# Two-layer trunk with latent attention, cross-attention, gated FFN and gated recurrence

A Trainium2 kernel in Tile, and a series of changes to it. Each change is traced through the code, then its result is given.

The kernel keeps 512 tokens as eight [128, 512] feature tiles in SBUF and runs an attention-and-pooling layer, a gated linear recurrence layer, two cross-attentions and two FFNs. The fp32 operands of the projections, scores and value products are split into a rounded part and a remainder, and each such product takes three matmuls accumulated in one PSUM bank, most of them through `mm3`. ScalarE and VectorE evacuate the banks, GpSimd takes SBUF elementwise work, and weights stream by DMA into the `wraw` ring and are split into the `whi` and `wlo` rings. Activation pairs alternate between the tags `act0` and `act1`, sixteen slots each. Data dependencies and slot releases order everything, since the code writes no semaphore itself.

## The inputs

The reference program's inputs, by name, type and shape:

~~~text
x: float32 [1, 512, 1024]
mem: float32 [1, 256, 1024]
positions: int32 [1, 512]
ev_norm: float32 [1, 1024]
ev_w_in: float32 [1, 1024, 928]
ev_pool_w: float32 [1, 4, 128, 128]
ev_pool_scale: float32 [1, 512]
ev_q_norm: float32 [1, 256]
ev_w_q_up: float32 [1, 256, 768]
ev_kv_norm: float32 [1, 128]
ev_w_kv_up: float32 [1, 128, 1024]
ev_w_out: float32 [1, 1024, 1024]
od_norm: float32 [1, 1024]
od_w_in: float32 [1, 1024, 2048]
od_conv_w: float32 [1, 4, 1024]
od_conv_b: float32 [1, 1024]
od_w_rgate: float32 [1, 4, 256, 256]
od_b_rgate: float32 [1, 1024]
od_w_igate: float32 [1, 4, 256, 256]
od_b_igate: float32 [1, 1024]
od_lambda: float32 [1, 1024]
od_w_out: float32 [1, 1024, 1024]
xa_norm_x: float32 [2, 1024]
xa_norm_mem: float32 [2, 1024]
xa_w_q: float32 [2, 1024, 1024]
xa_w_kv: float32 [2, 1024, 2048]
xa_w_o: float32 [2, 1024, 1024]
ffn_norm: float32 [2, 1024]
ffn_w_gate_up: float32 [2, 1024, 5632]
ffn_w_down: float32 [2, 2816, 1024]
final_norm: float32 [1024]
~~~

## The kernel

This version passes the check below.

~~~python
import math
from contextlib import ExitStack
import concourse.bass as bass
import concourse.tile as tile
from concourse import mybir
from concourse.masks import make_causal_mask, make_identity
from concourse._compat import with_exitstack
F32 = mybir.dt.float32
F32R = mybir.dt.float32r
BF16 = mybir.dt.bfloat16
I32 = mybir.dt.int32
AF = mybir.ActivationFunctionType
ALU = mybir.AluOpType
AX = mybir.AxisListType
PSUM = bass.MemoryType.PSUM
P = 128
T = 512
D = 1024
KD = D // P
NT = T // P
MEM = 256
NMT = MEM // P
HEADS = 8
QKD = 96
NOPE = 64
ROPE = 32
VD = 64
XHEADS = 4
XHD = 256
DFF = 2816
NF = DFF // P
FFN_PARTS = (8, 8, 6)
WARM = 12
EPS = 1e-6
PADW = 16
WINDOWS = (2, 4, 8, 16)
BANKS = {"mm": 2, "att": 2, "s": 2, "tr": 2}
VEC = {}
_off = 0
for _n, _w in (
    ("ev_norm", 8), ("ev_pool_scale", 4), ("ev_q_norm", 2), ("ev_kv_norm", 1),
    ("od_norm", 8), ("od_conv_w", 32), ("od_conv_b", 8), ("od_b_rgate", 8),
    ("od_b_igate", 8), ("od_lambda", 8), ("xa_norm_x", 16), ("xa_norm_mem", 16),
    ("ffn_norm", 16), ("final_norm", 8),
):
    VEC[_n] = _off
    _off += _w
NVEC = _off
CONST_INVF = 0
CONST_HALFPI = 1
CONST_CNT = 2
NCONST = CONST_CNT + len(WINDOWS) * PADW
TWO_PI_1 = 6.28125
TWO_PI_2 = 0.0019350051879882812
TWO_PI_3 = 3.019813448190689e-07
TWO_PI_4 = 1.0253376606378076e-11
class Weights:
    def __init__(self, kern, ap, name, parts=None, low=None):
        self.kern, self.ap, self.name = kern, ap, name
        self.low = low or kern.nc.vector
        self.pools = parts or (kern.wraw, kern.whi, kern.wlo)
        self.n, _, self.F = ap.shape
        self.group = max(1, 1024 // self.F)
        self.raw = {}
        self.parts = {}
    def get(self, i):
        if i in self.parts:
            return self.parts[i]
        k, nc, F = self.kern, self.kern.nc, self.F
        g = i // self.group
        if g not in self.raw:
            lo = g * self.group
            cnt = min(self.group, self.n - lo)
            raw = self.pools[0].tile([P, self.group, F], F32, name=f"{self.name}_raw{g}", tag="wraw")
            nc.sync.dma_start(raw[:, :cnt, :], self.ap[lo:lo + cnt].rearrange("n p f -> p n f"))
            self.raw[g] = raw
        src = self.raw[g][:, i % self.group, :]
        hi = self.pools[1].tile([P, F], F32R, name=f"{self.name}_h{i}", tag="whi")
        lo = self.pools[2].tile([P, F], F32R, name=f"{self.name}_l{i}", tag="wlo")
        nc.scalar.copy(hi, src)
        self.low.tensor_sub(lo, src, hi[:, :].bitcast(F32))
        self.parts[i] = (hi, lo)
        return hi, lo
class Trunk:
    def __init__(self, ctx, tc, ins, out):
        self.ctx, self.tc, self.nc, self.ins, self.out = ctx, tc, tc.nc, ins, out
        pool = lambda name, bufs=1, **kw: ctx.enter_context(tc.tile_pool(name=name, bufs=bufs, **kw))
        self.cst = pool("cst")
        self.xp = pool("xp")
        self.kfp = pool("kfp")
        self.wraw = pool("wraw", 2)
        self.whi = pool("whi", 3)
        self.wlo = pool("wlo", 3)
        self.inp = pool("inp", 4)
        self.actp = pool("act", 16)
        self.tp = pool("tmp", 2)
        self.rp = pool("rp", 1)
        self.sm = pool("sm", 12)
        self.psum = pool("psum", 2, space=PSUM)
        self.uid = 0
        self.flip = 0
    def nm(self, s):
        self.uid += 1
        return f"{s}_{self.uid}"
    def pair(self, side, n=T):
        return tuple(self.actp.tile([P, n], F32R, name=self.nm(f"act{side}"), tag=f"act{side}") for _ in range(2))
    def tmp(self, tag="t0", n=T, dt=F32):
        return self.tp.tile([P, n], dt, name=self.nm(tag), tag=tag)
    def small(self, n=4, tag="sm", bufs=12):
        return self.sm.tile([P, n], F32, name=self.nm(tag), tag=tag, bufs=bufs)
    def bank(self, tag="mm"):
        if tag == "any":
            self.flip ^= 1
            tag = ("mm", "att")[self.flip]
        return self.psum.tile([P, T], F32, name=self.nm(tag), tag=tag, bufs=BANKS[tag])
    def vec(self, name, c=0, n=1):
        o = VEC[name] + c
        return self.vecs[:, o:o + n]
    def split(self, src, hi, lo, scale=None):
        nc = self.nc
        if scale is None:
            nc.scalar.copy(hi, src)
            nc.vector.tensor_sub(lo, src, hi.bitcast(F32))
        else:
            nc.scalar.activation(hi, src, AF.Copy, scale=scale)
            nc.vector.scalar_tensor_tensor(lo, src, scale, hi.bitcast(F32), op0=ALU.mult, op1=ALU.subtract)
    def mm3(self, out, terms):
        nc = self.nc
        last = len(terms) - 1
        for i, (wh, wl, xh, xl) in enumerate(terms):
            nc.tensor.matmul(out, wh, xh, start=i == 0, stop=False)
            nc.tensor.matmul(out, wh, xl, start=False, stop=False)
            nc.tensor.matmul(out, wl, xh, start=False, stop=i == last)
    def rstd_cols(self, *sums, inner=None, bank="tr"):
        nc = self.nc
        ps = self.bank(bank)
        n = sum(s[2] for s in sums)
        v, y, w, r = (self.small(8) for _ in range(4))
        o = 0
        for ssq, dim, nt, _ in sums:
            terms = ssq if isinstance(ssq, tuple) else (ssq,)
            for t in range(nt):
                for i, a in enumerate(terms):
                    nc.tensor.matmul(ps[:, o + t:o + t + 1], a[:, t * P:(t + 1) * P], self.ones[:, 0:1],
                                     start=i == 0, stop=i == len(terms) - 1)
            o += nt
        o = 0
        if inner is not None:
            sq = self.small(8)
            nc.vector.tensor_mul(sq[:, :inner.shape[-1]], inner, inner)
        for _, dim, nt, _ in sums:
            if inner is None:
                nc.vector.tensor_scalar(v[:, o:o + nt], ps[:, o:o + nt], 1.0 / dim, EPS, op0=ALU.mult, op1=ALU.add)
            else:
                nc.vector.scalar_tensor_tensor(v[:, o:o + nt], ps[:, o:o + nt], 1.0 / dim, sq[:, :nt],
                                               op0=ALU.mult, op1=ALU.mult)
            o += nt
        if inner is not None:
            nc.vector.tensor_scalar(v[:, :n], v[:, :n], EPS, None, op0=ALU.add)
        nc.gpsimd.tensor_tensor(y[:, :n], v[:, :n], self.mhalf[:, :n], op=ALU.pow)
        nc.vector.tensor_mul(w[:, :n], y[:, :n], y[:, :n])
        nc.vector.tensor_mul(w[:, :n], w[:, :n], v[:, :n])
        nc.vector.tensor_scalar(w[:, :n], w[:, :n], -0.5, 1.5, op0=ALU.mult, op1=ALU.add)
        nc.vector.tensor_mul(r[:, :n], y[:, :n], w[:, :n])
        res, o = [], 0
        for _, _, nt, scale in sums:
            if inner is not None:
                nc.vector.scalar_tensor_tensor(r[:, o:o + nt], r[:, o:o + nt], scale or 1.0, inner,
                                               op0=ALU.mult, op1=ALU.mult)
            elif scale is not None:
                nc.vector.tensor_scalar(r[:, o:o + nt], r[:, o:o + nt], scale, None, op0=ALU.mult)
            res.append(r[:, o:o + nt])
            o += nt
        return res
    def bcast(self, cols, nt=NT, bank="tr"):
        nc = self.nc
        diag = self.tmp("t2", nt * P)
        for t in range(nt):
            nc.vector.tensor_scalar(diag[:, t * P:(t + 1) * P], self.ident, cols[:, t:t + 1], None, op0=ALU.mult)
        ps = self.bank(bank)
        nc.tensor.matmul(ps[:, :nt * P], self.ones, diag[:, :nt * P], start=True, stop=True)
        return ps
    def norm_row(self, ssq, dim):
        ps = self.bcast(self.rstd_cols((ssq, dim, NT, None))[0])
        R = self.rp.tile([P, T], F32, name=self.nm("R"), tag="R")
        self.nc.scalar.copy(R, ps)
        return R
    def add_square(self, ssq, src, first):
        nc = self.nc
        n = src.shape[-1]
        if first:
            nc.scalar.activation(ssq[:, :n], src, AF.Square)
        else:
            sq = self.tmp("t2", n)
            nc.scalar.activation(sq[:, :n], src, AF.Square)
            nc.gpsimd.tensor_add(ssq[:, :n], ssq[:, :n], sq[:, :n])
    def new_ssq(self):
        return self.rp.tile([P, T], F32, name=self.nm("ssq"), tag="ssq")
    def next_norm(self, side, gain, off):
        return {"side": side, "gain": gain, "off": off, "ssq": self.new_ssq(), "xg": []}
    def feed(self, nxt, m, x=None):
        x = self.x[m] if x is None else x
        if nxt["gain"] is not None:
            h, l = self.pair(nxt["side"])
            self.split(x, h, l, scale=self.vec(nxt["gain"], nxt["off"] + m))
            nxt["xg"].append((h, l))
        self.add_square(nxt["ssq"], x, m == 0)
    def linear(self, W, blk, xs, off=0, bank="mm"):
        h, l = W.get(blk)
        ps = self.bank(bank)
        self.mm3(ps, [(h[:, off + k * P:off + (k + 1) * P], l[:, off + k * P:off + (k + 1) * P], xh, xl)
                      for k, (xh, xl) in enumerate(xs)])
        return ps
    def residual(self, m, ps, nxt=None, src=None):
        self.nc.vector.tensor_add(self.x[m], ps, self.x[m] if src is None else src)
        if nxt is not None:
            self.feed(nxt, m)
    def out_proj(self, W, ys, nxt, base=0, bank="mm", first=False):
        for m in range(KD):
            src = self.load_x(m) if first else None
            self.residual(m, self.linear(W, base + m, ys, bank=bank), nxt, src)
    def setup(self):
        nc, ins = self.nc, self.ins
        c = self.cst
        self.vecs = c.tile([P, NVEC], F32, name="vecs", tag="vecs")
        nc.scalar.dma_start(self.vecs, ins["vecs"])
        self.ones = c.tile([P, P], F32, name="ones", tag="ones")
        nc.gpsimd.memset(self.ones, 1.0)
        warm = self.bank("tr")
        for _ in range(WARM):
            nc.tensor.matmul(warm[:, :P], self.ones, self.ones, start=True, stop=True)
        self.Rmem = None
        nxt = self.next_norm(0, "ev_norm", 0)
        self.Win = Weights(self, ins["ev_w_in"], "evin")
        for m in range(KD):
            xt = self.actp.tile([P, T], F32, name=self.nm("xin"), tag="act1")
            nc.sync.dma_start(xt, ins["xT"][m * P:(m + 1) * P, :])
            self.feed(nxt, m, xt)
            if m in (0, 2, 4, 6):
                self.Win.get(m // 2)
        self.ident = c.tile([P, P], F32, name="ident", tag="ident")
        make_identity(nc, self.ident)
        self.mhalf = c.tile([P, 8], F32, name="mhalf", tag="mhalf")
        nc.gpsimd.memset(self.mhalf, -0.5)
        self.identb = c.tile([P, P], BF16, name="identb", tag="identb")
        make_identity(nc, self.identb)
        self.maskb = c.tile([P, P], BF16, name="maskb", tag="maskb")
        make_causal_mask(nc, self.maskb, mask_val=-1e30)
        self.kc = c.tile([P, NCONST], F32, name="kc", tag="kc")
        nc.scalar.dma_start(self.kc, ins["consts"])
        return nxt
    def load_x(self, m):
        xt = self.inp.tile([P, T + PADW], F32, name=self.nm("xin"), tag="in")[:, :T]
        self.nc.sync.dma_start(xt, self.ins["xT"][m * P:(m + 1) * P, :])
        return xt
    def mem_load(self, keys):
        if keys:
            self.keys = self.kfp.tile([P, KD, MEM], F32, name=self.nm("keys"), tag="keys")
            tiles = [self.keys[:, m:m + 2, :] for m in range(0, KD, 2)]
        else:
            tiles = [self.inp.tile([P, 2, MEM], F32, name=self.nm("mem"), tag="in") for _ in range(KD // 2)]
        for i, t in enumerate(tiles):
            self.nc.sync.dma_start(t, self.ins["memT"][i * 2 * P:(i + 1) * 2 * P, :].rearrange("(m p) t -> p m t", p=P))
        return [t[:, i, :] for t in tiles for i in range(2)]
    def mem_gained(self, layer, pool, tag, keys=True):
        nc = self.nc
        mem = self.mem_load(keys)
        mg = pool.tile([P, 2, KD, MEM], F32R, name=self.nm("mg"), tag=tag)
        if self.Rmem is None:
            ssq = self.new_ssq()
            for m in range(KD):
                self.add_square(ssq, mem[m], m == 0)
            ps = self.bcast(self.rstd_cols((ssq, D, NMT, None), bank="mm")[0], NMT, bank="mm")
            self.Rmem = self.cst.tile([P, MEM], F32, name="Rmem", tag="Rmem")
            nc.scalar.copy(self.Rmem, ps[:, :MEM])
        res = []
        for m in range(KD):
            nc.gpsimd.tensor_mul(mem[m], mem[m], self.Rmem)
            self.split(mem[m], mg[:, 0, m, :], mg[:, 1, m, :], scale=self.vec("xa_norm_mem", layer * KD + m))
            res.append((mg[:, 0, m, :], mg[:, 1, m, :]))
        return res
    def mem_keys(self, layer, mg, m0, m1, low=None):
        if m0 == 0:
            self.Wk = Weights(self, self.ins["xa_w_k"], f"xk{layer}", low=low)
        Wk = self.Wk
        for m in range(m0, m1):
            wh, wl = Wk.get(layer * KD + m)
            ps = self.bank("mm")
            self.mm3(ps[:, :MEM], [(wh[:, k * P:(k + 1) * P], wl[:, k * P:(k + 1) * P], *mg[k]) for k in range(KD)])
            self.nc.scalar.copy(self.keys[:, m, :], ps[:, :MEM])
    def rope_table(self, pool, C):
        nc, v = self.nc, self.nc.vector
        CH = P // (ROPE // 2)
        W = T // CH
        nc.gpsimd.memset(C[:NOPE, :], 1.0)
        def tl(name, dt=F32):
            return pool.tile([P, W], dt, name=name, tag=name)
        pi, r, q, qh, ql, tail = tl("rp_i", I32), tl("rp_r"), tl("rp_q"), tl("rp_h", F32R), tl("rp_l"), tl("rp_t")
        nc.scalar.dma_start(pi, self.ins["pos_chunks"])
        v.tensor_copy(r, pi)
        v.tensor_scalar(r, r, self.kc[:, CONST_INVF:CONST_INVF + 1], None, op0=ALU.mult)
        def sub(dst, mult, piece):
            v.scalar_tensor_tensor(dst, mult, -piece, dst, op0=ALU.mult, op1=ALU.add)
        inv = 1.0 / (2.0 * math.pi)
        big = 1.5 * 2.0 ** 33
        v.tensor_scalar(q, r, inv, big, op0=ALU.mult, op1=ALU.add)
        v.tensor_scalar(q, q, big, None, op0=ALU.subtract)
        v.tensor_copy(qh, q)
        qhf = qh[:, :].bitcast(F32)
        v.tensor_sub(ql, q, qhf)
        sub(r, qhf, TWO_PI_1)
        sub(r, ql, TWO_PI_1)
        sub(r, qhf, TWO_PI_2)
        sub(r, ql, TWO_PI_2)
        v.tensor_scalar(tail, qhf, -TWO_PI_3, None, op0=ALU.mult)
        sub(tail, ql, TWO_PI_3)
        sub(tail, q, TWO_PI_4)
        big = 1.5 * 2.0 ** 23
        v.tensor_scalar(q, r, inv, big, op0=ALU.mult, op1=ALU.add)
        v.tensor_scalar(q, q, big, None, op0=ALU.subtract)
        sub(r, q, TWO_PI_1)
        sub(r, q, TWO_PI_2)
        sub(tail, q, TWO_PI_3)
        sub(tail, q, TWO_PI_4)
        v.tensor_add(r, r, tail)
        lim = 3.1415925
        v.tensor_scalar(r, r, lim, -lim, op0=ALU.min, op1=ALU.max)
        cos, sin, neg = tl("rp_c"), tl("rp_s"), tl("rp_n")
        nc.scalar.activation(q, r, AF.Abs)
        nc.scalar.activation(cos, q, AF.Sin, scale=-1.0, bias=self.kc[:, CONST_HALFPI:CONST_HALFPI + 1])
        nc.scalar.activation(sin, r, AF.Sin)
        nc.scalar.activation(neg, r, AF.Sin, scale=-1.0)
        for i, src in enumerate((cos, cos, neg, sin)):
            dst = C[NOPE + i * 16:NOPE + (i + 1) * 16, :]
            nc.scalar.dma_start(dst.rearrange("f (c t) -> f c t", c=CH), src[:, :])
    def even(self, nrm, nxt_spec):
        nc, ins, tc = self.nc, self.ins, self.tc
        xg, YS = nrm["xg"], nrm["side"]
        QS = 1 - YS
        Win = self.Win
        with ExitStack() as ctx:
            pool = ctx.enter_context(tc.tile_pool(name="ev", bufs=1))
            def ptile(name, n=T, dt=F32R):
                return pool.tile([P, n], dt, name=name, tag=name)
            C = ptile("ropeC", dt=F32)
            with tc.tile_pool(name="rope", bufs=1) as rope:
                self.rope_table(rope, C)
            pt = ctx.enter_context(tc.tile_pool(name="evpt", bufs=2))
            wsm = [ctx.enter_context(tc.tile_pool(name=f"evw{i}", bufs=1)) for i in "rhl"]
            z = [self.linear(Win, m, xg, bank="any") for m in range(4)]
            rx, = self.rstd_cols((nrm["ssq"], D, NT, None))
            R = self.rp.tile([P, T], F32, name=self.nm("R"), tag="R")
            nc.scalar.copy(R, self.bcast(rx))
            sq = [self.tmp(t) for t in ("t0", "t0", "t1")]
            cq = []
            for m in range(2):
                nc.scalar.activation(sq[m], z[m], AF.Square)
                h, l = ptile(f"cqh{m}"), ptile(f"cql{m}")
                self.split(z[m], h, l, scale=self.vec("ev_q_norm", m))
                cq.append((h, l))
            nc.scalar.activation(sq[2], z[2], AF.Square)
            rq, rk = self.rstd_cols(((sq[0], sq[1]), 256, NT, QKD ** -0.5), (sq[2], P, NT, None), inner=rx)
            Rk = self.tmp("t1")
            nc.scalar.copy(Rk, self.bcast(rk))
            ck = self.tmp("t0")
            nc.vector.scalar_tensor_tensor(ck, z[2], self.vec("ev_kv_norm"), Rk, op0=ALU.mult, op1=ALU.mult)
            ckh, ckl = ptile("ckh"), ptile("ckl")
            self.split(ck, ckh, ckl)
            cs, sw, rr = slice(NOPE, NOPE + ROPE), slice(NOPE + ROPE, P), slice(NOPE, P)
            kr = self.tmp("t0")
            nc.vector.tensor_mul(kr[rr], z[3][rr], R[rr])
            ta, tb = self.tmp("t1"), self.tmp("t1")
            nc.vector.tensor_mul(ta[rr], kr[rr], C[rr])
            nc.vector.tensor_mul(tb[cs], kr[sw], C[sw])
            nc.vector.tensor_mul(tb[sw], kr[cs], C[cs])
            nc.vector.tensor_add(ta[rr], ta[rr], tb[rr])
            qst = [[self.pair(QS) for _ in range(2)] for _ in range(2)]
            kst = [[self.pair(QS) for _ in range(2)] for _ in range(2)]
            krh, krl = kst[0][0]
            self.split(ta[rr], krh[rr], krl[rr])
            for kh, kl in (kst[0][1], *kst[1]):
                nc.scalar.copy(kh[rr], krh[rr].bitcast(F32))
                nc.vector.tensor_copy(kl[rr], krl[rr])
            CQ = C
            nc.vector.tensor_mul(CQ, self.bcast(rq), C)
            def u_tile(g):
                ps = self.linear(Win, 4 + g, xg)
                u = self.inp.tile([P, T + PADW], F32, name=self.nm("pu"), tag="in")
                nc.gpsimd.memset(u[:, :PADW], 0.0)
                nc.vector.tensor_mul(u[:, PADW:], ps, R)
                return u
            def pool_tile(g, u):
                s, start = u, 0
                for e in range(g + 1):
                    w = 1 << e
                    d = self.tmp("t1", T + PADW)
                    a = start + w
                    nc.gpsimd.tensor_add(d[:, a:], s[:, a:], s[:, a - w:T + PADW - w])
                    s, start = d, a
                hd = self.small(PADW, "hd", 2)
                o = CONST_CNT + g * PADW
                nc.vector.tensor_mul(hd, s[:, PADW:2 * PADW], self.kc[:, o:o + PADW])
                pooled = s[:, PADW:]
                nc.vector.scalar_tensor_tensor(pooled, pooled, 1.0 / WINDOWS[g], u[:, PADW:],
                                               op0=ALU.mult, op1=ALU.subtract)
                nc.vector.tensor_sub(pooled[:, :PADW], hd, u[:, PADW:2 * PADW])
                ph, pl = (pt.tile([P, T], F32R, name=self.nm("pp"), tag=f"pp{i}", bufs=1) for i in "hl")
                self.split(pooled, ph, pl)
                ps = self.bank("mm")
                o = slice(g * P, (g + 1) * P)
                self.mm3(ps, [(wph[:, o], wpl[:, o], ph, pl)])
                y = self.pair(YS)
                self.split(ps, *y, scale=self.vec("ev_pool_scale", g))
                y_pool.append(y)
            Wqkv = Weights(self, ins["ev_qkv"], "evqkv", wsm)
            KO, VO = 4 * P, 5 * P
            def q_head(h, wh, wl):
                o = (h % 2) * 2 * P
                ps = self.bank("att")
                self.mm3(ps, [(wh[:, o + k * P:o + (k + 1) * P], wl[:, o + k * P:o + (k + 1) * P], *cq[k])
                              for k in range(2)])
                t = self.tmp("t0")
                nc.vector.tensor_mul(t, ps, CQ)
                qh, ql = qst[h // 2 % 2][h % 2]
                nc.scalar.copy(qh, t)
                nc.gpsimd.tensor_sub(ql, t, qh[:, :].bitcast(F32))
                return qh, ql
            def k_pair(p, wh, wl):
                ps = self.bank("att")
                self.mm3(ps, [(wh[:, KO:KO + P], wl[:, KO:KO + P], ckh, ckl)])
                for i, (kh, kl) in enumerate(kst[p % 2]):
                    self.split(ps[i * NOPE:(i + 1) * NOPE], kh[:NOPE], kl[:NOPE])
                return kst[p % 2]
            def v_pair(wh, wl):
                ps = self.bank("att")
                for t in range(NT):
                    ts = slice(t * P, (t + 1) * P)
                    self.mm3(ps[:, ts], [(ckh[:, ts], ckl[:, ts], wh[:, VO:VO + P], wl[:, VO:VO + P])])
                h = pt.tile([P, T], F32R, name=self.nm("vh"), tag="vh", bufs=1)
                l = pt.tile([P, T], F32R, name=self.nm("vl"), tag="vl", bufs=1)
                self.split(ps, h, l)
                return h, l
            def attend(h, q, k, v, yh, yl):
                qh, ql = q
                kh, kl = k
                pr = [pt.tile([P, (i + 1) * P], F32, name=self.nm("pr"), tag=f"pr{i}", bufs=1 if i == 2 else 2) for i in range(NT)]
                for grp in ((0, 1), (2,), (3,)):
                    s = self.bank("s")
                    reg = {}
                    o = 0
                    for i in grp:
                        n = (i + 1) * P
                        qs = slice(i * P, n)
                        r = s[:, o:o + n]
                        nc.tensor.matmul(r, qh[:, qs], kh[:, :n], start=True, stop=False)
                        nc.tensor.matmul(r, qh[:, qs], kl[:, :n], start=False, stop=False)
                        nc.tensor.matmul(r, ql[:, qs], kh[:, :n], start=False, stop=False)
                        nc.tensor.matmul(s[:, o + n - P:o + n], self.identb, self.maskb, start=False, stop=True)
                        reg[i] = r
                        o += n
                    for i in grp:
                        self.softmax_row(reg[i], pr[i])
                tiles = {}
                for grp in ((0,), (1,), (2, 3)):
                    tr = self.bank("tr")
                    pos, o = {}, 0
                    for j in grp:
                        pos[j] = o
                        for i in range(j, NT):
                            nc.tensor.transpose(tr[:, o:o + P], pr[i][:, j * P:(j + 1) * P], self.ident)
                            o += P
                    b = 2 if grp == (0,) else 1
                    th = pt.tile([P, o], F32R, name=self.nm("pth"), tag=f"pth{grp[0]}", bufs=b)
                    tl = pt.tile([P, o], F32R, name=self.nm("ptl"), tag=f"ptl{grp[0]}", bufs=b)
                    self.split(tr[:, :o], th, tl)
                    for j in grp:
                        sl = slice(pos[j], pos[j] + T - j * P)
                        tiles[j] = th[:, sl], tl[:, sl]
                ps = self.bank("att")
                vh, vl = v
                for j in range(NT):
                    vs = slice(j * P, (j + 1) * P)
                    o = ps[:, j * P:]
                    th, tl = tiles[j]
                    nc.tensor.matmul(o, vh[:, vs], th, start=j == 0, stop=False)
                    nc.tensor.matmul(o, vh[:, vs], tl, start=False, stop=False)
                    nc.tensor.matmul(o, vl[:, vs], th, start=False, stop=j == NT - 1)
                rs = slice((h % 2) * VD, (h % 2 + 1) * VD)
                self.split(ps[rs], yh[rs], yl[rs])
            y_att = []
            def qkv_pair(p):
                wh, wl = Wqkv.get(p)
                q = [q_head(2 * p + i, wh, wl) for i in range(2)]
                return q, k_pair(p, wh, wl), (wh, wl)
            def att_pair(p, q, k, v):
                y = self.pair(YS)
                for i in range(2):
                    attend(2 * p + i, q[i], k[i], v, *y)
                y_att.append(y)
            us = [u_tile(g) for g in range(4)]
            y_pool = []
            wph, wpl = Weights(self, ins["ev_pool"], "evp").get(0)
            qkv = qkv_pair(0)
            for p in range(HEADS // 2):
                q, k, w = qkv
                v = v_pair(*w)
                qkv = qkv_pair(p + 1) if p + 1 < HEADS // 2 else None
                att_pair(p, q, k, v)
                if p == 0:
                    mg = self.mem_gained(0, self.xp, "x")
                else:
                    self.mem_keys(0, mg, 2 * p - 2, 2 * p, nc.gpsimd)
                pool_tile(p, us[p])
            self.mem_keys(0, mg, 6, KD)
            nxt = self.next_norm(QS, *nxt_spec)
            xall = self.xp.tile([P, KD, T], F32, name="x", tag="x")
            self.x = [xall[:, m, :] for m in range(KD)]
            self.out_proj(Weights(self, ins["ev_w_out"], "evout"), y_pool + y_att, nxt, first=True)
        return nxt
    def softmax_row(self, s, pr):
        nc = self.nc
        mx, sm, rc = self.small(1, "sx"), self.small(1, "sx"), self.small(1, "sx")
        nc.vector.reduce_max(mx, s, axis=AX.X, negate=True)
        nc.scalar.activation(pr, s, AF.Exp, bias=mx, scale=1.0, accum_out=sm)
        nc.vector.reciprocal(rc, sm)
        nc.gpsimd.tensor_scalar(pr, pr, rc, 0.0, op0=ALU.mult, op1=ALU.add)
    def cross(self, layer, nrm, nxt_spec, mg=None):
        nc, ins, tc = self.nc, self.ins, self.tc
        xg, OS = nrm["xg"], nrm["side"]
        QS = 1 - OS
        with ExitStack() as ctx:
            kvp = ctx.enter_context(tc.tile_pool(name=f"xkv{layer}", bufs=1))
            if mg is None:
                mg = self.mem_gained(layer, kvp, "mg", keys=False)
            Wv = Weights(self, ins["xa_w_v"], f"xv{layer}")
            Wq = Weights(self, ins["xa_w_q"], f"xq{layer}")
            Wo = Weights(self, ins["xa_w_o"], f"xo{layer}")
            def k_tile(m):
                h = kvp.tile([P, MEM], F32R, name=self.nm("kh"), tag=f"kh{m}")
                l = kvp.tile([P, MEM], F32R, name=self.nm("kl"), tag=f"kl{m}")
                self.split(self.keys[:, m, :], h, l)
                return h, l
            def v_half(half):
                banks = [self.bank("mm"), self.bank("att")]
                for kp in range(KD // 2):
                    wh, wl = Wv.get((layer * 2 + half) * (KD // 2) + kp)
                    for k2 in range(2):
                        k = 2 * kp + k2
                        ws = slice(k2 * T, (k2 + 1) * T)
                        for t in range(NMT):
                            ts = slice(t * P, (t + 1) * P)
                            a, b = mg[k]
                            nc.tensor.matmul(banks[t], a[:, ts], wh[:, ws], start=k == 0, stop=False)
                            nc.tensor.matmul(banks[t], a[:, ts], wl[:, ws], start=False, stop=False)
                            nc.tensor.matmul(banks[t], b[:, ts], wh[:, ws], start=False, stop=k == KD - 1)
                res = []
                for t in range(NMT):
                    h = kvp.tile([P, T], F32R, name=self.nm("vh"), tag=f"vh{half}{t}")
                    l = kvp.tile([P, T], F32R, name=self.nm("vl"), tag=f"vl{half}{t}")
                    self.split(banks[t], h, l)
                    res.append((h, l))
                return res
            def q_tile(m):
                ps = self.linear(Wq, layer * KD + m, xg)
                h, l = self.pair(QS)
                self.split(ps, h, l)
                return h, l
            def scores(hd):
                prs = []
                for half in range(NT // 2):
                    s = self.bank("s")
                    pr = kvp.tile([P, T], F32, name=self.nm("xpr"), tag="xpr", bufs=4)
                    for i in range(2):
                        t = 2 * half + i
                        ts = slice(t * P, (t + 1) * P)
                        self.mm3(s[:, i * MEM:(i + 1) * MEM],
                                 [(qs[2 * hd + d][0][:, ts], qs[2 * hd + d][1][:, ts], *kt[2 * hd + d])
                                  for d in range(2)])
                    mx, sm, rc = self.small(2, "sx"), self.small(2, "sx"), self.small(2, "sx")
                    s3 = s.rearrange("p (a b) -> p a b", a=2)
                    nc.vector.reduce_max(mx, s3, axis=AX.X, negate=True)
                    nc.vector.tensor_mul(mx, mx, sc[:, 2 * half:2 * half + 2])
                    for i in range(2):
                        t = 2 * half + i
                        sl = slice(i * MEM, (i + 1) * MEM)
                        nc.scalar.activation(pr[:, sl], s[:, sl], AF.Exp, scale=sc[:, t:t + 1],
                                             bias=mx[:, i:i + 1], accum_out=sm[:, i:i + 1])
                    nc.vector.reciprocal(rc, sm)
                    for i in range(2):
                        sl = slice(i * MEM, (i + 1) * MEM)
                        nc.gpsimd.tensor_scalar(pr[:, sl], pr[:, sl], rc[:, i:i + 1], 0.0, op0=ALU.mult, op1=ALU.add)
                    prs.append(pr)
                return prs
            def transposed(prs):
                res = []
                for j in range(NMT):
                    tr = self.bank("tr")
                    for t in range(NT):
                        o = (t % 2) * MEM + j * P
                        nc.tensor.transpose(tr[:, t * P:(t + 1) * P], prs[t // 2][:, o:o + P], self.ident)
                    h, l = self.pair(QS)
                    self.split(tr, h, l)
                    res.append((h, l))
                return res
            def values(hd, pT):
                for d in range(2):
                    half, c0 = divmod(hd * XHD + d * P, T)
                    ps = self.bank("att")
                    self.mm3(ps, [(vv[half][j][0][:, c0:c0 + P], vv[half][j][1][:, c0:c0 + P], *pT[j])
                                  for j in range(NMT)])
                    h, l = self.pair(OS)
                    self.split(ps, h, l)
                    o.append((h, l))
            sc = self.rstd_cols((nrm["ssq"], D, NT, XHD ** -0.5))[0]
            qs, kt, vv, o, prs = [], [], [], [], []
            for hd in range(XHEADS):
                for m in (2 * hd, 2 * hd + 1):
                    qs.append(q_tile(m))
                    kt.append(k_tile(m))
                prs.append(scores(hd))
            for hd in range(XHEADS):
                if hd % 2 == 0:
                    vv.append(v_half(hd // 2))
                values(hd, transposed(prs[hd]))
            nxt = self.next_norm(QS, *nxt_spec)
            self.out_proj(Wo, o, nxt, base=layer * KD)
        return nxt
    def ffn(self, layer, nrm, nxt_spec):
        nc, ins = self.nc, self.ins
        xg, side = nrm["xg"], nrm["side"]
        if nxt_spec is None:
            tail = lambda name, bufs: self.ctx.enter_context(self.tc.tile_pool(name=name, bufs=bufs))
            self.tail_pools = [tail("tailh", KD), tail("taill", KD)]
            self.outp = tail("out", 1)
        Wg = Weights(self, ins["ffn_gu"], f"gu{layer}")
        R = None
        nxt = None
        f0 = 0
        for pi, nf in enumerate(FFN_PARTS):
            last = nxt_spec is None and pi == len(FFN_PARTS) - 1
            parts = [self.wraw] + self.tail_pools if last else None
            Wd = Weights(self, ins[f"ffn_down{pi}"], f"dn{layer}_{pi}", parts)
            hs = []
            for f in range(f0, f0 + nf):
                pg = self.linear(Wg, (layer * NF + f) * 2, xg, bank="mm")
                pu = self.linear(Wg, (layer * NF + f) * 2 + 1, xg, bank="att")
                if R is None:
                    R = self.norm_row(nrm["ssq"], D)
                t = self.tmp("t0")
                nc.vector.tensor_mul(t, pg, R)
                nc.scalar.activation(t, t, AF.Silu)
                u = self.tmp("t1")
                nc.vector.tensor_mul(u, pu, R)
                nc.gpsimd.tensor_mul(u, u, t)
                h, l = self.pair(1 - side)
                self.split(u, h, l)
                hs.append((h, l))
            f0 += nf
            if last:
                self.tail(Wd, hs, layer * KD)
                break
            if f0 == NF:
                nxt = self.next_norm(side, *nxt_spec)
            self.out_proj(Wd, hs, nxt, base=layer * KD, bank="any")
        return nxt
    def odd(self, nrm, nxt_spec):
        nc, ins, tc = self.nc, self.ins, self.tc
        xg, side = nrm["xg"], nrm["side"]
        other = 1 - side
        Win = Weights(self, ins["od_w_in"], "odin")
        Wg = Weights(self, ins["od_gates"], "odg")
        Wo = Weights(self, ins["od_w_out"], "odout")
        with ExitStack() as ctx:
            pool = ctx.enter_context(tc.tile_pool(name="od", bufs=1))
            lru = ctx.enter_context(tc.tile_pool(name="odl", bufs=2))
            rst = pool.tile([P, T], F32, name="rst", tag="rst")
            pi = pool.tile([P, T], I32, name="opos", tag="opos")
            nc.scalar.dma_start(pi, ins["positions"].to_broadcast([P, T]))
            nc.vector.tensor_copy(rst, pi)
            nc.vector.tensor_scalar(rst, rst, 0.0, 1e4, op0=ALU.is_equal, op1=ALU.mult)
            sp = lambda s: pool.tile([P, KD], F32, name=s, tag=s)
            lam = self.vec("od_lambda", 0, KD)
            u, z, z2, ser, c8 = sp("sp_u"), sp("sp_z"), sp("sp_z2"), sp("sp_s"), sp("sp_c")
            nc.scalar.activation(u, lam, AF.Abs)
            nc.scalar.activation(u, u, AF.Exp, scale=-1.0)
            nc.vector.tensor_scalar(z, u, 2.0, None, op0=ALU.add)
            nc.vector.reciprocal(z, z)
            nc.vector.tensor_mul(z, z, u)
            nc.vector.tensor_mul(z2, z, z)
            nc.vector.tensor_scalar(ser, z2, 1.0 / 17, 1.0 / 15, op0=ALU.mult, op1=ALU.add)
            for d in (13, 11, 9, 7, 5, 3, 1):
                nc.vector.tensor_mul(ser, ser, z2)
                nc.vector.tensor_scalar(ser, ser, 1.0 / d, None, op0=ALU.add)
            nc.vector.tensor_mul(ser, ser, z)
            nc.vector.tensor_scalar(c8, lam, -1.0, 0.0, op0=ALU.mult, op1=ALU.max)
            nc.vector.scalar_tensor_tensor(c8, ser, 2.0, c8, op0=ALU.mult, op1=ALU.add)
            nc.vector.tensor_scalar(c8, c8, 8.0, None, op0=ALU.mult)
            xc = []
            def conv_tile(m):
                ps = self.linear(Win, KD + m, xg)
                xb = lru.tile([P, T + 3], F32, name=self.nm("xb"), tag="xb")
                nc.gpsimd.memset(xb[:, :3], 0.0)
                nc.vector.tensor_mul(xb[:, 3:], ps, self.Rrow)
                t = self.tmp("t0")
                w = lambda j: self.vec("od_conv_w", j * KD + m)
                nc.vector.tensor_scalar(t, xb[:, 0:T], w(0), self.vec("od_conv_b", m), op0=ALU.mult, op1=ALU.add)
                for j in range(1, 4):
                    nc.vector.scalar_tensor_tensor(t, xb[:, j:j + T], w(j), t, op0=ALU.mult, op1=ALU.add)
                h, l = self.pair(other)
                self.split(t, h, l)
                xc.append((h, l))
            lt = lambda s: lru.tile([P, T], F32, name=self.nm(s), tag=s)
            hs = []
            def lru_head(hd):
                xs = xc[2 * hd:2 * hd + 2]
                ms = (2 * hd, 2 * hd + 1)
                rs, is_, as_, ts = [], [], [], []
                for d, m in enumerate(ms):
                    for lst, name, off, bias in ((rs, "r", d, "od_b_rgate"), (is_, "i", 2 + d, "od_b_igate")):
                        ps = self.linear(Wg, hd, xs, off=off * 2 * P, bank="att")
                        t = lt(name)
                        nc.scalar.activation(t, ps, AF.Sigmoid, bias=self.vec(bias, m))
                        lst.append(t)
                for d, m in enumerate(ms):
                    nc.vector.scalar_tensor_tensor(rs[d], rs[d], c8[:, m:m + 1], rst, op0=ALU.mult, op1=ALU.add)
                    a, th = lt("a"), lt("th")
                    nc.scalar.activation(a, rs[d], AF.Exp, scale=-1.0)
                    nc.scalar.activation(th, rs[d], AF.Tanh)
                    nc.scalar.activation(rs[d], a, AF.Square)
                    nc.vector.scalar_tensor_tensor(th, rs[d], 1.0, th, op0=ALU.add, op1=ALU.mult)
                    as_.append(a)
                    ts.append(th)
                for d, m in enumerate(ms):
                    xh, xl = xs[d]
                    nc.scalar.activation(ts[d], ts[d], AF.Sqrt)
                    nc.vector.tensor_add(rs[d], xh.bitcast(F32), xl.bitcast(F32))
                    nc.gpsimd.tensor_mul(is_[d], is_[d], rs[d])
                    nc.vector.tensor_mul(ts[d], ts[d], is_[d])
                    h = pool.tile([P, T], F32, name=f"h{m}", tag=f"h{m}")
                    nc.vector.tensor_tensor_scan(h, as_[d], ts[d], 0.0, op0=ALU.mult, op1=ALU.add)
                    hs.append(h)
            ys = []
            def gate_tile(m):
                ps = self.linear(Win, m, xg)
                t = self.tmp("t1")
                nc.vector.tensor_mul(t, ps, self.Rrow)
                nc.scalar.activation(t, t, AF.Gelu_apprx_tanh)
                nc.vector.tensor_mul(t, t, hs[m])
                h, l = self.pair(other)
                self.split(t, h, l)
                ys.append((h, l))
            self.Rrow = self.norm_row(nrm["ssq"], D)
            for hd in range(4):
                conv_tile(2 * hd)
                conv_tile(2 * hd + 1)
                lru_head(hd)
                if hd == 1:
                    mg = self.mem_gained(1, pool, "mg")
            self.mem_keys(1, mg, 0, KD)
            for m in range(KD):
                gate_tile(m)
            nxt = self.next_norm(side, *nxt_spec)
            self.out_proj(Wo, ys, nxt)
        return nxt
    def tail(self, W, ys, base):
        nc = self.nc
        H = T // 2
        nt = NT // 2
        for half in range(2):
            hs = slice(half * H, (half + 1) * H)
            ssq = self.tmp("t0")[:, :H]
            for m in range(KD):
                wh, wl = W.get(base + m)
                ps = self.bank(("mm", "att", "s")[m % 3])[:, :H]
                self.mm3(ps, [(wh[:, k * P:(k + 1) * P], wl[:, k * P:(k + 1) * P], yh[:, hs], yl[:, hs])
                              for k, (yh, yl) in enumerate(ys)])
                x = self.x[m][:, hs]
                nc.vector.tensor_add(x, ps, x)
                if m == 0:
                    nc.scalar.activation(ssq, x, AF.Square)
                    continue
                sq = self.tmp("t2")[:, :H]
                nc.scalar.activation(sq, x, AF.Square)
                if m < KD - 1:
                    nc.gpsimd.tensor_add(ssq, ssq, sq)
                if half == 1:
                    self.finish(m - 1, 0, H, R)
            if half == 1:
                self.finish(KD - 1, 0, H, R)
            R = self.bcast(self.rstd_cols(((ssq, sq), D, nt, None))[0], nt)
        for m in range(KD):
            self.finish(m, 1, H, R)
    def finish(self, m, half, H, R):
        nc = self.nc
        hs = slice(half * H, (half + 1) * H)
        t = self.outp.tile([P, H], F32, name=self.nm("o"), tag=f"o{m}")
        nc.vector.scalar_tensor_tensor(t, self.x[m][:, hs], self.vec("final_norm", m), R[:, :H],
                                       op0=ALU.mult, op1=ALU.mult)
        nc.sync.dma_start(self.out[m * P:(m + 1) * P, hs], t)
@with_exitstack
def tile_trunk(ctx: ExitStack, tc: tile.TileContext, ins, out, stop=99):
    k = Trunk(ctx, tc, ins, out)
    nrm = k.setup()
    stages = [
        lambda n: k.even(n, ("xa_norm_x", 0)),
        lambda n: k.cross(0, n, ("ffn_norm", 0)),
        lambda n: k.ffn(0, n, ("od_norm", 0)),
        lambda n: k.odd(n, ("xa_norm_x", KD)),
        lambda n: k.cross(1, n, ("ffn_norm", KD)),
        lambda n: k.ffn(1, n, None),
    ]
    for s in stages[:stop]:
        nrm = s(nrm)
    if stop < len(stages):
        for m in range(KD):
            k.nc.sync.dma_start(out[m * P:(m + 1) * P, :], k.x[m])
def layout(inputs):
    import numpy as np
    a = {n: np.asarray(v) for n, v in inputs.items()}
    con = np.ascontiguousarray
    def mt(w):
        k, m = w.shape
        return w.reshape(k // P, P, m // P, P).transpose(2, 1, 0, 3).reshape(m // P, P, k)
    def cols(v):
        return v.reshape(-1, P).T
    d = {}
    d["xT"] = con(a["x"][0].T)
    d["memT"] = con(a["mem"][0].T)
    d["positions"] = con(a["positions"])
    d["pos_chunks"] = con(np.tile(a["positions"].reshape(8, T // 8), (16, 1)))
    z = a["ev_w_in"][0]
    kr = z[:, 896:928]
    ks = np.concatenate([kr[:, 16:], kr[:, :16]], axis=1)
    d["ev_w_in"] = con(mt(np.concatenate([z[:, 512:896], kr, ks, kr, ks, z[:, :512]], axis=1)))
    q = a["ev_w_q_up"][0].reshape(2, P, HEADS, QKD)
    q = np.concatenate([q, q[..., 80:96], q[..., 64:80]], axis=-1)
    q = q.transpose(2, 1, 0, 3).reshape(4, 2, P, 2 * P).transpose(0, 2, 1, 3).reshape(4, P, 4 * P)
    kv = a["ev_w_kv_up"][0].reshape(P, 4, 2, 2, NOPE).transpose(1, 0, 3, 2, 4).reshape(4, P, 2 * P)
    d["ev_qkv"] = con(np.concatenate([q, kv], axis=2))
    d["ev_pool"] = con(a["ev_pool_w"][0].transpose(1, 0, 2).reshape(1, P, 512))
    d["ev_w_out"] = con(mt(a["ev_w_out"][0]))
    d["od_w_in"] = con(mt(a["od_w_in"][0]))
    g = np.stack([a["od_w_rgate"][0], a["od_w_igate"][0]], axis=1)
    d["od_gates"] = con(g.reshape(4, 2, 2, P, 2, P).transpose(0, 3, 1, 4, 2, 5).reshape(4, P, 1024))
    d["od_w_out"] = con(mt(a["od_w_out"][0]))
    L = a["xa_w_q"].shape[0]
    d["xa_w_q"] = con(np.concatenate([mt(a["xa_w_q"][i]) for i in range(L)]))
    d["xa_w_k"] = con(np.concatenate([mt(a["xa_w_kv"][i][:, :D]) for i in range(L)]))
    v = a["xa_w_kv"][:, :, D:].reshape(L, 4, 2, P, 2, T)
    d["xa_w_v"] = con(v.transpose(0, 4, 1, 3, 2, 5).reshape(L * 8, P, 2 * T))
    d["xa_w_o"] = con(np.concatenate([mt(a["xa_w_o"][i]) for i in range(L)]))
    gu = a["ffn_w_gate_up"].reshape(L, KD, P, 2, NF, P)
    d["ffn_gu"] = con(gu.transpose(0, 4, 3, 2, 1, 5).reshape(L * NF * 2, P, D))
    f0 = 0
    for i, nf in enumerate(FFN_PARTS):
        d[f"ffn_down{i}"] = con(np.concatenate([mt(a["ffn_w_down"][l][f0 * P:(f0 + nf) * P]) for l in range(L)]))
        f0 += nf
    parts = {n: cols(a[n]) for n in VEC}
    d["vecs"] = con(np.concatenate([parts[n] for n in VEC], axis=1))
    c = np.zeros((P, NCONST), np.float32)
    invf = np.float32(10000.0) ** (-np.arange(0, ROPE, 2, dtype=np.float32) / np.float32(ROPE))
    c[:, CONST_INVF] = invf[np.arange(P) // 8]
    c[:, CONST_HALFPI] = math.pi / 2
    for i, w in enumerate(WINDOWS):
        c[:, CONST_CNT + i * PADW:CONST_CNT + (i + 1) * PADW] = 1.0 / np.minimum(np.arange(PADW) + 1, w)
    d["consts"] = c
    return d
def kernel(**inputs):
    import numpy as np
    import concourse.bacc as bacc
    from concourse.bass_utils import run_bass_kernel_spmd
    arrays = layout(inputs)
    nc = bacc.Bacc("TRN2", target_bir_lowering=False, num_devices=1)
    ins = {n: nc.dram_tensor(f"in_{n}_dram", v.shape, mybir.dt.from_np(v.dtype), kind="ExternalInput").ap()
           for n, v in arrays.items()}
    out = nc.dram_tensor("out_0_dram", (D, T), F32, kind="ExternalOutput").ap()
    with tile.TileContext(nc, schedule_with_timeline_sim=True) as tc:
        tile_trunk(tc, ins, out)
    r = run_bass_kernel_spmd(nc, [{f"in_{n}_dram": v for n, v in arrays.items()}], core_ids=[0])
    return np.ascontiguousarray(np.asarray(r.results[0]["out_0_dram"]).T)[None]
~~~

## The check

Each version is built for the chip and then run in the instruction-level simulator with its race detector on. The run must end, and the outputs must be finite and agree with the reference within bounds. A version can fail by a data race (a PSUM bank conflict among them), a semaphore race, a deadlock, NaN or inf, wrong values, a read of memory that it has not written, or a refusal by the build. The simulator fills memory that was never written with NaN and refuses most reads of bytes that still belong to an earlier tile. Tile gives a tile its slot at its first write; tiles of one tag take their slots in the order in which the code first writes them, while other ready work may be reordered; a deadlock over slots is found when the kernel is built.

## Change 1, to the kernel above

~~~diff
--- before.py
+++ after.py
@@ -1,5 +1,5 @@
 import math
-from contextlib import ExitStack
+from contextlib import ExitStack, contextmanager
 import concourse.bass as bass
 import concourse.tile as tile
 from concourse import mybir
@@ -709,56 +709,72 @@
                 h, l = self.pair(other)
                 self.split(t, h, l)
                 xc.append((h, l))
-            lt = lambda s: lru.tile([P, T], F32, name=self.nm(s), tag=s)
             hs = []
-            def lru_head(hd):
-                xs = xc[2 * hd:2 * hd + 2]
-                ms = (2 * hd, 2 * hd + 1)
-                rs, is_, as_, ts = [], [], [], []
-                for d, m in enumerate(ms):
-                    for lst, name, off, bias in ((rs, "r", d, "od_b_rgate"), (is_, "i", 2 + d, "od_b_igate")):
-                        ps = self.linear(Wg, hd, xs, off=off * 2 * P, bank="att")
-                        t = lt(name)
-                        nc.scalar.activation(t, ps, AF.Sigmoid, bias=self.vec(bias, m))
-                        lst.append(t)
-                for d, m in enumerate(ms):
-                    nc.vector.scalar_tensor_tensor(rs[d], rs[d], c8[:, m:m + 1], rst, op0=ALU.mult, op1=ALU.add)
-                    a, th = lt("a"), lt("th")
-                    nc.scalar.activation(a, rs[d], AF.Exp, scale=-1.0)
-                    nc.scalar.activation(th, rs[d], AF.Tanh)
-                    nc.scalar.activation(rs[d], a, AF.Square)
-                    nc.vector.scalar_tensor_tensor(th, rs[d], 1.0, th, op0=ALU.add, op1=ALU.mult)
-                    as_.append(a)
-                    ts.append(th)
-                for d, m in enumerate(ms):
-                    xh, xl = xs[d]
-                    nc.scalar.activation(ts[d], ts[d], AF.Sqrt)
-                    nc.vector.tensor_add(rs[d], xh.bitcast(F32), xl.bitcast(F32))
-                    nc.gpsimd.tensor_mul(is_[d], is_[d], rs[d])
-                    nc.vector.tensor_mul(ts[d], ts[d], is_[d])
-                    h = pool.tile([P, T], F32, name=f"h{m}", tag=f"h{m}")
-                    nc.vector.tensor_tensor_scan(h, as_[d], ts[d], 0.0, op0=ALU.mult, op1=ALU.add)
-                    hs.append(h)
+            table = []
+            def act(out, src, fn, **kw):
+                table.append(nc.scalar.activation(out, src, fn, **kw).ins)
+            @contextmanager
+            def run():
+                if not table:
+                    yield
+                    return
+                with tc.issue_after(table[-1]):
+                    yield
+            def lru_heads(heads):
+                ms = [2 * hd + d for hd in heads for d in range(2)]
+                rs, is_, ts = {}, {}, {}
+                with run():
+                    for m in ms:
+                        hd, d = divmod(m, 2)
+                        xs = xc[2 * hd:2 * hd + 2]
+                        for lst, name, off, bias in ((rs, "r", d, "od_b_rgate"), (is_, "i", 2 + d, "od_b_igate")):
+                            ps = self.linear(Wg, hd, xs, off=off * 2 * P, bank="att")
+                            lst[m] = lru.tile([P, T], F32, name=self.nm(name), tag=name, bufs=4)
+                            act(lst[m], ps, AF.Sigmoid, bias=self.vec(bias, m))
+                    for m in ms:
+                        xh, xl = xc[m]
+                        x = self.tmp("t1")
+                        nc.gpsimd.tensor_add(x, xh[:, :].bitcast(F32), xl[:, :].bitcast(F32))
+                        nc.gpsimd.tensor_mul(is_[m], is_[m], x)
+                        nc.vector.scalar_tensor_tensor(rs[m], rs[m], c8[:, m:m + 1], rst, op0=ALU.mult, op1=ALU.add)
+                with run():
+                    for m in ms:
+                        ts[m] = pool.tile([P, T], F32, name=f"h{m}", tag=f"h{m}")
+                        a2 = self.tmp("t0")
+                        act(ts[m], rs[m], AF.Tanh)
+                        act(a2, rs[m], AF.Exp, scale=-2.0)
+                        act(rs[m], rs[m], AF.Exp, scale=-1.0)
+                        nc.vector.scalar_tensor_tensor(ts[m], a2, 1.0, ts[m], op0=ALU.add, op1=ALU.mult)
+                with run():
+                    for m in ms:
+                        act(ts[m], ts[m], AF.Sqrt)
+                        nc.vector.tensor_mul(is_[m], ts[m], is_[m])
+                        nc.vector.tensor_tensor_scan(ts[m], rs[m], is_[m], 0.0, op0=ALU.mult, op1=ALU.add)
+                        hs.append(ts[m])
             ys = []
             def gate_tile(m):
                 ps = self.linear(Win, m, xg)
-                t = self.tmp("t1")
+                t = self.actp.tile([P, T], F32, name=self.nm("g"), tag=f"act{other}")
                 nc.vector.tensor_mul(t, ps, self.Rrow)
-                nc.scalar.activation(t, t, AF.Gelu_apprx_tanh)
+                return t
+            self.Rrow = self.norm_row(nrm["ssq"], D)
+            for m in range(4):
+                conv_tile(m)
+            lru_heads((0, 1))
+            for m in range(4, KD):
+                conv_tile(m)
+            lru_heads((2, 3))
+            mg = self.mem_gained(1, pool, "mg")
+            self.mem_keys(1, mg, 0, KD)
+            gates = [gate_tile(m) for m in range(KD)]
+            with run():
+                for m, t in enumerate(gates):
+                    act(t, t, AF.Gelu_apprx_tanh)
+            for m, t in enumerate(gates):
                 nc.vector.tensor_mul(t, t, hs[m])
                 h, l = self.pair(other)
                 self.split(t, h, l)
                 ys.append((h, l))
-            self.Rrow = self.norm_row(nrm["ssq"], D)
-            for hd in range(4):
-                conv_tile(2 * hd)
-                conv_tile(2 * hd + 1)
-                lru_head(hd)
-                if hd == 1:
-                    mg = self.mem_gained(1, pool, "mg")
-            self.mem_keys(1, mg, 0, KD)
-            for m in range(KD):
-                gate_tile(m)
             nxt = self.next_norm(side, *nxt_spec)
             self.out_proj(Wo, ys, nxt)
         return nxt
~~~

The change regroups the activations of `odd` by function under `issue_after`, processes heads in pairs, and holds eight gate tiles under tag `act{other}` until their products are split into `ys`. Two things are to be checked: whether the ordering edges from `run` agree with the waits for tile slots, and whether the sixteen `act{other}` slots cover the gate tiles and `ys` pairs live at every `split`.

The second `lru_heads` call enters `run` with `table[-1]` equal to the `Sqrt` of `m = 3`. Its `Sigmoid` outputs also wait for `r` and `i` slots, which the first call's scans free, and those scans need no activation later than that `Sqrt`. The `Gelu_apprx_tanh` edge starts at the `Sqrt` of `m = 7`, which reads no gate tile. These edges agree with the slot waits.

In `odd`, `side` is 0 and `other` is 1, and tag `act1` has 16 slots. `nc.vector.tensor_mul(t, t, hs[m])` leaves the product in the gate tile, so the last reader of `t` is the `tensor_sub` in `split`. Writing pair `m` needs 2m earlier tiles, 8 - m gates and 2 new tiles: 16 at `m = 6`, 17 at `m = 7`.

The last `h` takes the sixteenth slot and `l` waits. Gate 7 is freed only by the `tensor_sub` that writes `l`. The other fifteen tiles are read by all eight `out_proj` blocks. Blocks 0 and 1 hold both `mm` banks until a matmul reads that `l`, so blocks 2 to 7 never start. The circle is closed: deadlock.

Verdict: it deadlocks.

Result: the version deadlocked.

~~~text
DeadlockException: Deadlock detected!
Tile mm_975_7277 (needed by I-7278, InstMatmult from kernel.py::131) is waiting for a slot of tag 'mm' of pool 'psum' (bufs=2); all of that tag's slots are held by mm_968_7201, mm_971_7238.
Tile odout_h3_7312 (needed by I-7314, InstTensorCopy from kernel.py::80) is waiting for a slot of tag 'whi' of pool 'whi' (bufs=3); all of that tag's slots are held by odout_h0_7197, odout_h1_7234, odout_h2_7273.
Tile odout_raw5_7388 (needed by I-7389, InstDMACopy from kernel.py::75) is waiting for a slot of tag 'wraw' of pool 'wraw' (bufs=2); all of that tag's slots are held by odout_raw3_7310, odout_raw4_7349.
[cut]
~~~

## Change 2, to the kernel above

~~~diff
--- before.py
+++ after.py
@@ -1,5 +1,5 @@
 import math
-from contextlib import ExitStack
+from contextlib import ExitStack, contextmanager
 import concourse.bass as bass
 import concourse.tile as tile
 from concourse import mybir
@@ -709,56 +709,72 @@
                 h, l = self.pair(other)
                 self.split(t, h, l)
                 xc.append((h, l))
-            lt = lambda s: lru.tile([P, T], F32, name=self.nm(s), tag=s)
             hs = []
-            def lru_head(hd):
-                xs = xc[2 * hd:2 * hd + 2]
-                ms = (2 * hd, 2 * hd + 1)
-                rs, is_, as_, ts = [], [], [], []
-                for d, m in enumerate(ms):
-                    for lst, name, off, bias in ((rs, "r", d, "od_b_rgate"), (is_, "i", 2 + d, "od_b_igate")):
-                        ps = self.linear(Wg, hd, xs, off=off * 2 * P, bank="att")
-                        t = lt(name)
-                        nc.scalar.activation(t, ps, AF.Sigmoid, bias=self.vec(bias, m))
-                        lst.append(t)
-                for d, m in enumerate(ms):
-                    nc.vector.scalar_tensor_tensor(rs[d], rs[d], c8[:, m:m + 1], rst, op0=ALU.mult, op1=ALU.add)
-                    a, th = lt("a"), lt("th")
-                    nc.scalar.activation(a, rs[d], AF.Exp, scale=-1.0)
-                    nc.scalar.activation(th, rs[d], AF.Tanh)
-                    nc.scalar.activation(rs[d], a, AF.Square)
-                    nc.vector.scalar_tensor_tensor(th, rs[d], 1.0, th, op0=ALU.add, op1=ALU.mult)
-                    as_.append(a)
-                    ts.append(th)
-                for d, m in enumerate(ms):
-                    xh, xl = xs[d]
-                    nc.scalar.activation(ts[d], ts[d], AF.Sqrt)
-                    nc.vector.tensor_add(rs[d], xh.bitcast(F32), xl.bitcast(F32))
-                    nc.gpsimd.tensor_mul(is_[d], is_[d], rs[d])
-                    nc.vector.tensor_mul(ts[d], ts[d], is_[d])
-                    h = pool.tile([P, T], F32, name=f"h{m}", tag=f"h{m}")
-                    nc.vector.tensor_tensor_scan(h, as_[d], ts[d], 0.0, op0=ALU.mult, op1=ALU.add)
-                    hs.append(h)
+            table = []
+            def act(out, src, fn, **kw):
+                table.append(nc.scalar.activation(out, src, fn, **kw).ins)
+            @contextmanager
+            def run():
+                if not table:
+                    yield
+                    return
+                with tc.issue_after(table[-1]):
+                    yield
+            def lru_heads(heads):
+                ms = [2 * hd + d for hd in heads for d in range(2)]
+                rs, is_, ts = {}, {}, {}
+                with run():
+                    for m in ms:
+                        hd, d = divmod(m, 2)
+                        xs = xc[2 * hd:2 * hd + 2]
+                        for lst, name, off, bias in ((rs, "r", d, "od_b_rgate"), (is_, "i", 2 + d, "od_b_igate")):
+                            ps = self.linear(Wg, hd, xs, off=off * 2 * P, bank="att")
+                            lst[m] = lru.tile([P, T], F32, name=self.nm(name), tag=name, bufs=4)
+                            act(lst[m], ps, AF.Sigmoid, bias=self.vec(bias, m))
+                    for m in ms:
+                        xh, xl = xc[m]
+                        x = self.tmp("t1")
+                        nc.gpsimd.tensor_add(x, xh[:, :].bitcast(F32), xl[:, :].bitcast(F32))
+                        nc.gpsimd.tensor_mul(is_[m], is_[m], x)
+                        nc.vector.scalar_tensor_tensor(rs[m], rs[m], c8[:, m:m + 1], rst, op0=ALU.mult, op1=ALU.add)
+                with run():
+                    for m in ms:
+                        ts[m] = pool.tile([P, T], F32, name=f"h{m}", tag=f"h{m}")
+                        a2 = self.tmp("t0")
+                        act(ts[m], rs[m], AF.Tanh)
+                        act(a2, rs[m], AF.Exp, scale=-2.0)
+                        act(rs[m], rs[m], AF.Exp, scale=-1.0)
+                        nc.vector.scalar_tensor_tensor(ts[m], a2, 1.0, ts[m], op0=ALU.add, op1=ALU.mult)
+                with run():
+                    for m in ms:
+                        act(ts[m], ts[m], AF.Sqrt)
+                        nc.vector.tensor_mul(is_[m], ts[m], is_[m])
+                        nc.vector.tensor_tensor_scan(ts[m], rs[m], is_[m], 0.0, op0=ALU.mult, op1=ALU.add)
+                        hs.append(ts[m])
             ys = []
             def gate_tile(m):
                 ps = self.linear(Win, m, xg)
-                t = self.tmp("t1")
+                t = self.actp.tile([P, T], F32, name=self.nm("g"), tag=f"act{other}")
                 nc.vector.tensor_mul(t, ps, self.Rrow)
-                nc.scalar.activation(t, t, AF.Gelu_apprx_tanh)
-                nc.vector.tensor_mul(t, t, hs[m])
+                return t
+            self.Rrow = self.norm_row(nrm["ssq"], D)
+            for m in range(4):
+                conv_tile(m)
+            lru_heads((0, 1))
+            for m in range(4, KD):
+                conv_tile(m)
+            lru_heads((2, 3))
+            mg = self.mem_gained(1, pool, "mg")
+            self.mem_keys(1, mg, 0, KD)
+            gates = [gate_tile(m) for m in range(KD)]
+            with run():
+                for m, t in enumerate(gates):
+                    act(t, t, AF.Gelu_apprx_tanh)
+            for m, t in enumerate(gates):
+                nc.vector.tensor_mul(hs[m], t, hs[m])
                 h, l = self.pair(other)
-                self.split(t, h, l)
+                self.split(hs[m], h, l)
                 ys.append((h, l))
-            self.Rrow = self.norm_row(nrm["ssq"], D)
-            for hd in range(4):
-                conv_tile(2 * hd)
-                conv_tile(2 * hd + 1)
-                lru_head(hd)
-                if hd == 1:
-                    mg = self.mem_gained(1, pool, "mg")
-            self.mem_keys(1, mg, 0, KD)
-            for m in range(KD):
-                gate_tile(m)
             nxt = self.next_norm(side, *nxt_spec)
             self.out_proj(Wo, ys, nxt)
         return nxt
~~~

The change groups the activations of `odd` by function under `issue_after`, holds eight gate tiles under tag `act{other}`, and writes each gated product into `hs[m]` before splitting it. Two things are to be checked: whether each gate tile's slot is released in time for the last `ys` pair, and whether the four `r` and `i` buffers are released by the first `lru_heads` call before the second needs them.

`nc.vector.tensor_mul(hs[m], t, hs[m])` is the last reader of gate tile `t`, and its output lies in tag `h{m}` of pool `od`, so it needs no `act1` slot. The sixteen `xc` tiles that held the tag before are read by the `Wg` matmuls and the GpSimd additions, which need no gate. When pair `m` is written, 2m earlier tiles, 7 - m gates and 2 new tiles are live. The sum is m + 9, which is 16 at `m = 7`, and the tag has 16 slots. The last pair fits.

Tags `r` and `i` have `bufs=4`, and the first `lru_heads` fills them with `m` from 0 to 3. The last reader of `rs[m]` and `is_[m]` is `tensor_tensor_scan`. It needs `ts[m]` in its own `h{m}` slot, the `Sqrt` of the same `m`, and `a2`, whose two `t0` slots are freed in turn by `scalar_tensor_tensor`. None of these waits for a tile of the second call. The edge into the second call's `Sigmoid` group starts at the `Sqrt` of `m = 3`, in the same direction as the slot waits, so all eight slots come free.

Verdict: it passes the check.

Result: the version passed the check.

## Change 3, on top of change 2

~~~diff
--- before.py
+++ after.py
@@ -672,9 +672,8 @@
         Wo = Weights(self, ins["od_w_out"], "odout")
         with ExitStack() as ctx:
             pool = ctx.enter_context(tc.tile_pool(name="od", bufs=1))
-            lru = ctx.enter_context(tc.tile_pool(name="odl", bufs=2))
             rst = pool.tile([P, T], F32, name="rst", tag="rst")
-            pi = pool.tile([P, T], I32, name="opos", tag="opos")
+            pi = self.tmp("t1", dt=I32)
             nc.scalar.dma_start(pi, ins["positions"].to_broadcast([P, T]))
             nc.vector.tensor_copy(rst, pi)
             nc.vector.tensor_scalar(rst, rst, 0.0, 1e4, op0=ALU.is_equal, op1=ALU.mult)
@@ -698,7 +697,7 @@
             xc = []
             def conv_tile(m):
                 ps = self.linear(Win, KD + m, xg)
-                xb = lru.tile([P, T + 3], F32, name=self.nm("xb"), tag="xb")
+                xb = self.tmp("t2", T + 3)
                 nc.gpsimd.memset(xb[:, :3], 0.0)
                 nc.vector.tensor_mul(xb[:, 3:], ps, self.Rrow)
                 t = self.tmp("t0")
@@ -720,23 +719,28 @@
                     return
                 with tc.issue_after(table[-1]):
                     yield
-            def lru_heads(heads):
-                ms = [2 * hd + d for hd in heads for d in range(2)]
-                rs, is_, ts = {}, {}, {}
-                with run():
-                    for m in ms:
-                        hd, d = divmod(m, 2)
-                        xs = xc[2 * hd:2 * hd + 2]
+            ms = range(KD)
+            rs, is_, ts = {}, {}, {}
+            def lru_gates():
+                for hd in range(4):
+                    conv_tile(2 * hd)
+                    conv_tile(2 * hd + 1)
+                    xs = xc[2 * hd:2 * hd + 2]
+                    for d in range(2):
+                        m = 2 * hd + d
                         for lst, name, off, bias in ((rs, "r", d, "od_b_rgate"), (is_, "i", 2 + d, "od_b_igate")):
                             ps = self.linear(Wg, hd, xs, off=off * 2 * P, bank="att")
-                            lst[m] = lru.tile([P, T], F32, name=self.nm(name), tag=name, bufs=4)
+                            if name == "i" and m < 4:
+                                lst[m] = self.inp.tile([P, T + PADW], F32, name=self.nm(name), tag="in")[:, :T]
+                            else:
+                                lst[m] = pool.tile([P, T], F32, name=self.nm(name), tag=f"{name}{m}")
                             act(lst[m], ps, AF.Sigmoid, bias=self.vec(bias, m))
-                    for m in ms:
                         xh, xl = xc[m]
                         x = self.tmp("t1")
                         nc.gpsimd.tensor_add(x, xh[:, :].bitcast(F32), xl[:, :].bitcast(F32))
                         nc.gpsimd.tensor_mul(is_[m], is_[m], x)
                         nc.vector.scalar_tensor_tensor(rs[m], rs[m], c8[:, m:m + 1], rst, op0=ALU.mult, op1=ALU.add)
+            def lru_scan():
                 with run():
                     for m in ms:
                         ts[m] = pool.tile([P, T], F32, name=f"h{m}", tag=f"h{m}")
@@ -758,20 +762,16 @@
                 nc.vector.tensor_mul(t, ps, self.Rrow)
                 return t
             self.Rrow = self.norm_row(nrm["ssq"], D)
-            for m in range(4):
-                conv_tile(m)
-            lru_heads((0, 1))
-            for m in range(4, KD):
-                conv_tile(m)
-            lru_heads((2, 3))
+            lru_gates()
             mg = self.mem_gained(1, pool, "mg")
-            self.mem_keys(1, mg, 0, KD)
             gates = [gate_tile(m) for m in range(KD)]
+            self.mem_keys(1, mg, 0, KD, None)
+            lru_scan()
             with run():
                 for m, t in enumerate(gates):
                     act(t, t, AF.Gelu_apprx_tanh)
             for m, t in enumerate(gates):
-                nc.vector.tensor_mul(hs[m], t, hs[m])
+                nc.gpsimd.tensor_mul(hs[m], t, hs[m])
                 h, l = self.pair(other)
                 self.split(hs[m], h, l)
                 ys.append((h, l))
~~~

The change drops pool `odl`, spreads its tiles over `tmp`, `inp` and `od`, computes all gates before one `lru_scan`, and moves the final product to GpSimd. Two things are to be checked: whether the four `in` slots can hold `is_[0]` to `is_[3]` until the scan without blocking another writer, and whether the enlarged `od` pool fits in SBUF beside the other open pools.

`is_[0]` to `is_[3]` fill the four `in` slots until their `tensor_tensor_scan`. Each scan reads `rs[m]` in its own `r{m}` tag and writes `ts[m]` in `h{m}`. Its activations wait for the last `Sigmoid`, which needs `att` banks and `xc` pairs, sixteen tiles in sixteen slots. Meanwhile `mem_gained(1, pool, "mg")` has `keys=True`, so `mem_load` writes into `kfp`, and `xb` now lies in `t2`. The next writer of tag `in` is `mem_gained` with `keys=False` in the later `cross`, on which no scan depends. The slots come free. The GpSimd product has all operands in SBUF and still frees each gate before its pair, leaving m + 9 tiles, at most 16.

Pool `od` holds `rst` 2 KiB, five small tiles 0.16, `i4` to `i7` 8, `r0` to `r7` 16, `h0` to `h7` 16 and `mg` 16: 58.16 KiB. The other open pools take `act` 64, `whi` and `wlo` 24, `xp` 16, `tmp` 12.2, `inp` 8.25, `wraw` 8, `kfp` 8, `rp` 4, `cst` 3.4 and `sm` 0.9, which is 148.7. The Trainium skill (SBUF — State Buffer) gives 208 KiB usable, so about 59.3 remain and `od` fits.

Verdict: it passes the check.

Result: the version passed the check.

## Change 4, on top of change 3

~~~diff
--- before.py
+++ after.py
@@ -672,8 +672,9 @@
         Wo = Weights(self, ins["od_w_out"], "odout")
         with ExitStack() as ctx:
             pool = ctx.enter_context(tc.tile_pool(name="od", bufs=1))
+            lru = ctx.enter_context(tc.tile_pool(name="odl", bufs=2))
             rst = pool.tile([P, T], F32, name="rst", tag="rst")
-            pi = self.tmp("t1", dt=I32)
+            pi = pool.tile([P, T], I32, name="opos", tag="opos")
             nc.scalar.dma_start(pi, ins["positions"].to_broadcast([P, T]))
             nc.vector.tensor_copy(rst, pi)
             nc.vector.tensor_scalar(rst, rst, 0.0, 1e4, op0=ALU.is_equal, op1=ALU.mult)
~~~

The change reopens pool `odl` without placing a tile in it and moves the positions tile `pi` from the `t1` ring to its own tag `opos` in pool `od`. Two things are to be checked: whether a pool that never receives a tile opens and closes without a build refusal, and whether `od` with `opos` added fits in SBUF beside the other open pools.

After `lru = ctx.enter_context(tc.tile_pool(name="odl", bufs=2))` no line calls `lru.tile`: `xb` comes from `self.tmp("t2", T + 3)`, and the `r` and `i` tiles come from `pool` and `self.inp`. Pool `odl` has no tag and claims no bytes, so it adds nothing to the sum.

Pool `od` has `bufs=1` and one slot per tag. `rst` and `opos` take 2 KiB each, the five `sp` tiles 32 bytes each, `i4` to `i7` 8 KiB, `r0` to `r7` 16, `h0` to `h7` 16 and `mg` 16. The total is 60.16 KiB per partition. Moving `pi` returns nothing to `tmp`, because the `t1` slot size is set by the `T + PADW` tiles of `pool_tile`.

The pools open around it are `act` 64, `whi` and `wlo` 24, `xp` 16, `tmp` 12.2, `inp` 8.25, `wraw` 8, `kfp` 8, `rp` 4, `cst` 3.4 and `sm` 0.9, together 148.7 KiB. The Trainium skill (SBUF — State Buffer) leaves 208 of 224 KiB after the DMA scratch. That leaves at most about 59.3 KiB for a pool of 60.16, so `od` cannot be placed and the build refuses it.

Verdict: the build refuses it.

Result: the version was refused by the build.

~~~text
ValueError: Not enough space for pool "od" with 60.15625 kb per partition, max_allocated=0 in MemoryType.SB. There was 59.15625 kb per partition left
  Pool allocated at kernel.py:674
  line 895, in kernel: tile_trunk(tc, ins, out)
~~~
